# A change to a kernel

A Trainium2 kernel in raw Bass. Each change is traced through the code before it is run; then its result is given, and at the end why.

## The inputs

From the reference program:

~~~python
D_MODEL = 1024
BATCH = 1
SEQ = 512
DEPTH = 1
HEAD_DIM = D_MODEL // 16
RET_HEADS = 8
NSA_HEADS = 8
NSA_KV_GROUPS = 2
HEADS_PER_GROUP = NSA_HEADS // NSA_KV_GROUPS
RET_WIDTH = RET_HEADS * HEAD_DIM
NSA_WIDTH = NSA_HEADS * HEAD_DIM
MIX_WIDTH = RET_WIDTH + NSA_WIDTH
KV_WIDTH = NSA_KV_GROUPS * HEAD_DIM
RET_CHUNK = 128
RET_ROPE_BASE = 10000.0
NSA_ROPE_BASE = 500000.0
ROPE_DIM = HEAD_DIM // 4
CMP_BLOCK = 32
CMP_STRIDE = 16
CMP_HIDDEN = 256
SLC_BLOCK = 64
SLC_TOPK = 16
WINDOW = 512
NSA_QBLK = 64
NEG = -1e30
BIG = 1e9
EPS = 1e-6
SPLITS = (RET_WIDTH, RET_WIDTH, RET_WIDTH, RET_WIDTH, NSA_WIDTH, 6 * KV_WIDTH, 3 * NSA_HEADS, NSA_WIDTH)
PROJ_WIDTH = sum(SPLITS)
MEM_LEN = 256
CONV_CH = 512
CONV_GROUPS = 8
CONV_WIDTH = 3
MOBA_HEADS = 8
MOBA_HEAD_DIM = 64
MOBA_WIDTH = MOBA_HEADS * MOBA_HEAD_DIM
MOBA_BLOCK = 256
MOBA_TOPK = 3
MOBA_QCHUNK = 16
MEM_HEADS = 4
MEM_HEAD_DIM = 128
MEM_WIDTH = MEM_HEADS * MEM_HEAD_DIM
N_BRANCH = 3
IN_COLS = sum(IN_SPLITS)
def setup_inputs(seed=0):
    out = dict(first_inputs(seed))
    for name, value in second_inputs(seed + 1).items():
        if name != "x":
            out[name + "_2"] = value
    return out
def setup_inputs(seed=0):
    import zlib
    import numpy as np
    out = dict(_drawn_inputs(seed))
    spreads = {}
    factors = {'g_post': 2.691,
     'cmp_pe_k': 8.0,
     'cmp_pe_v': 6.545,
     'g_mix_2': 3.185,
     'b_gate_2': 8.0,
     'conv_b_2': 26.444,
     'moba_q_gain_2': 32.975,
     'moba_k_gain_2': 32.206,
     'g_mem_2': 8.0,
     'memq_gain_2': 8.0,
     'memk_gain_2': 8.0,
     'g_ffn_2': 16.209,
     'ffn_conv_b_2': 22.848}
    for name, (base, spread) in spreads.items():
        noise = np.random.default_rng([zlib.crc32(name.encode()), seed]).standard_normal(out[name].shape)
        drawn = base * np.exp(spread * noise) if base else spread * noise
        out[name] = __import__('jax').numpy.asarray(drawn.astype(out[name].dtype))
    for name, factor in factors.items():
        out[name] = (out[name] * factor).astype(out[name].dtype)
    return out
~~~

## The kernel

This version passes the check below. Parts that the changes do not touch are left out, as marked.

~~~python
from contextlib import ExitStack
import numpy as np
import concourse.bass as bass
from concourse import mybir
ALU = mybir.AluOpType
ACT = mybir.ActivationFunctionType
F32 = mybir.dt.float32
F32R = mybir.dt.float32r
BF16 = mybir.dt.bfloat16
I32 = mybir.dt.int32
AX_X = mybir.AxisListType.X
P = 128
S = 512
D = 1024
NT = S // P
H = 8
DH = 64
MEM = 256
MH, MDH = 4, 128
KT = D // P
NCMP = 31
DFF = 2816
EPS = 1e-6
NEG = -1e30
TWO_PI_A = 6.28125
TWO_PI_B = float(np.float32(np.float16(2 * np.pi - TWO_PI_A)))
TWO_PI_C = float(2 * np.pi - TWO_PI_A - TWO_PI_B)
ROUND = 12582912.0
NF_RET, NF_NSA = 32, 8
NF = NF_RET + NF_NSA
C_INV, C_VSC, C_XI, C_TRI = 0, NF, NF + 8, NF + 16
C_ID = C_TRI + P
C_DEC = C_ID + P
C_CMPB = C_DEC + 4
C_ROW = C_CMPB + NT * 32
CST = C_ROW + NT
N_CONST, N_PARAM = 5, 2
COLS = (("b_ada", 24), ("g_pre", 8), ("g_post", 8), ("b_gate", 24), ("conv_w", 12), ("conv_b", 4), ("gq", 1),
        ("gk", 1), ("gmq", 1), ("gmk", 1), ("ffw", 88), ("cpe", 32), ("ca", 8), ("cb", 8), ("cg", 8), ("eps", 1),
        ("epsg", 1))
N_COLS = sum(n for _, n in COLS[:12])
def columns(a):
    tile = lambda v: v.reshape(-1, P).T
    pair = lambda v: np.tile(v, 2)[:, None]
    parts = [tile(a["b_ada"][0]), tile(a["g_pre"][0]), tile(a["g_post"][0]), tile(a["b_gate_2"]),
             tile(a["conv_w_2"].reshape(-1)), tile(a["conv_b_2"]), pair(a["moba_q_gain_2"]),
             pair(a["moba_k_gain_2"]), a["memq_gain_2"][:, None], a["memk_gain_2"][:, None],
             tile(a["ffn_conv_w_2"].reshape(-1)), tile(a["ffn_conv_b_2"]), tile(a["cmp_pe_k"].reshape(-1)),
             tile(a["cmp_pe_v"].reshape(-1))]
    return np.ascontiguousarray(np.concatenate(parts, axis=1))
def constants():
    c = np.zeros((P, CST), np.float32)
    f = np.float32
    c[:, C_INV:C_INV + NF_RET] = np.power(f(10000.0), -np.arange(NF_RET, dtype=f) / f(NF_RET))
    c[:, C_INV + NF_RET:C_INV + NF] = np.power(f(500000.0), -np.arange(NF_NSA, dtype=f) / f(NF_NSA))
    log_g = np.log1p(-np.power(2.0, -5.0 - np.arange(H)))
    p = np.arange(P)
    c[:, C_VSC:C_VSC + H] = np.exp(-(p[:, None] + 1.0) * log_g)
    even_odd = [0, 2, 4, 6, 1, 3, 5, 7]
    c[:, C_XI:C_XI + H] = np.exp((p[:, None] + 1.0) * log_g[even_odd])
    c[:, C_TRI:C_TRI + P] = p[:, None] <= p[None, :]
    for h in range(H):
        c[(h % 2) * DH:(h % 2) * DH + DH, C_DEC + h // 2] = np.exp(P * log_g[h])
    c[:, C_ID:C_ID + P] = np.eye(P, dtype=f)
    for t in range(NT):
        for n in range(32):
            ok = (n < NCMP) & (16 * n + 31 <= t * P + p)
            c[:, C_CMPB + t * 32 + n] = np.where(ok, 0.0, NEG)
        c[:, C_ROW + t] = (t * P + p >= 31)
    return c
PANELS1 = [
    ("N1", 2560, 512), ("N2", 3072, 280), ("NQ", 2048, 512), ("RQ", 0, 512), ("RK", 512, 512),
    ("RV", 1024, 512), ("NG", 3352, 512), ("RG", 1536, 512)]
PANELS2 = [("Q", "A", 1536), ("K", "A", 2048), ("V", "A", 2560), ("QM", "A", 3072),
           ("CC", "B", 512), ("CX", "B", 1024), ("CB", "B", 0)]
GATE0 = 3584
FFN_GROUPS = [4, 4, 4, 4, 4, 2]
class Plan:
    def __init__(self):
        self.beats, self.steps, self.units, self.src = [], [], [], []
    def panel(self, name, form, cols, srcs, tiles=4, base=0, n=512, **more):
        first = len(self.beats)
        for i, s in enumerate(srcs):
            self.units.append(s)
            for j in range(tiles):
                self.beats.append(dict(name=name, form=form, u=len(self.units) - 1, j=j, n=n,
                                       first=i == 0, last=i == len(srcs) - 1,
                                       kts=[(base[i] + q, q) for q in range(4)], steps=[], mid=[],
                                       unit_first=j == 0, bank=j, **more))
        return first
    def step(self, start, mid=False, **s):
        s["k"], s["place"] = len(self.steps), (start, bool(mid))
        self.steps.append(s)
        self.beats[start]["mid" if mid else "steps"].append(s["k"])
        return s["k"]
def segments(family):
    for a in range(0, H, 4):
        for e in range(2):
            for h in (a + e, a + e + 2):
                yield [(h, 3, 0)]
                yield [(h, 0, 0), (h, 2, P)]
            yield [(a + e, 1, 0), (a + e + 2, 1, 2 * P)]
def spread(pl, todo, b, mid, last, last_mid, also=()):
    places = []
    while (b, -mid) <= (last, -last_mid):
        places.append((b, mid))
        b, mid = (b, 0) if mid else (b + 1, 1)
    free = [p for p in places if not (p[1] == 0 and (p[0], 1) in also)]
    n = 0
    for place in places:
        if place in free:
            i = free.index(place)
            while n < len(todo) and n * len(free) // len(todo) <= i:
                pl.step(place[0], mid=bool(place[1]), **todo[n])
                n += 1
        if place in also:
            pl.step(place[0], mid=bool(place[1]), **also[place])
        if pl.steps[-1]["place"] != (place[0], bool(place[1])):
            pl.step(place[0], mid=bool(place[1]), kind="nop")
def make_plan():
    pl = Plan()
    step, beats = pl.step, pl.beats
    b0 = {}
    for name, c0, n in PANELS1:
        b0[name] = pl.panel(name, "A", c0, [("w_in", 512 * i, c0, n) for i in range(2)], base=[0, 4], n=n)
    def turns(name, to, nb, last=True):
        for j in range(NT):
            b = b0[name] + 4 + j
            step(b + 1, mid=True, kind="tr", to=to, j=j, nb=nb, beat=b)
            if j < NT - 1 or last:
                step(b + 1, kind="nop")
    def nop(b, mid=True):
        step(b, mid=mid, kind="nop")
    turns("N1", "n1", 4)
    nop(b0["N2"] + 1)
    turns("N2", "n2", 2, last=False)
    nop(b0["NQ"], 0)
    step(b0["NQ"] + 1, mid=True, kind="gp", c=0)
    step(b0["NQ"] + 1, kind="gp", c=1)
    nop(b0["NQ"] + 2)
    pl.cmv = step(b0["NQ"] + 2, kind="cmv")
    nop(b0["NQ"] + 3)
    step(b0["NQ"] + 4, mid=True, kind="hid")
    step(b0["NQ"] + 4, kind="kct")
    turns("NQ", "nq", 4, last=False)
    step(b0["RQ"], kind="gates")
    nop(b0["RQ"] + 1)
    todo = [dict(kind="cmp", j=t) for t in range(NT)]
    for br in range(2):
        todo += [dict(kind="sm", fam="nsa", br=br, segs=s) for s in segments("nsa")]
    also = {}
    for name in ("RQ", "RK"):
        for j in range(NT):
            b = b0[name] + 4 + j
            also[b + 1, 1] = dict(kind="tr", to=name.lower(), j=j, nb=4, beat=b)
    spread(pl, todo, b0["RQ"] + 1, 0, b0["NG"] + 2, 0, also)
    nop(b0["NG"] + 3)
    nop(b0["NG"] + 3, 0)
    ng, rg = b0["NG"] + 4, b0["RG"]
    for i in range(NT):
        step(ng + i, mid=True, kind="ret", j=i // 2, half=i % 2)
        step(ng + i, kind="trh", src="att", j=i, kt=12, beat=ng + i, flip=0)
    nth = NT
    for i, mid, kinds in ((0, 1, ("ret",)), (0, 0, (0,)), (1, 1, ("ret",)), (1, 0, ("ret", 1)), (2, 1, ("ret",)),
                          (2, 0, (2,)), (3, 1, ("nop", "nop")), (3, 0, (3,)), (4, 1, ("nop",))):
        for kind in kinds:
            if kind == "ret":
                step(rg + i, mid=bool(mid), kind="ret", j=nth // 2, half=nth % 2)
                nth += 1
            elif kind == "nop":
                nop(rg + i, mid)
            else:
                step(rg + i, mid=bool(mid), kind="gn", j=kind)
    wo = [pl.panel("WO", "A", c, [("w_out", 512 * i, 512 * c, 512) for i in (1, 0)], base=[12, 8], c=c)
          for c in range(2)]
    for j in range(NT):
        step(wo[0] + j, kind="trh", src="ret", j=j, kt=8, beat=b0["RG"] + 4 + j)
        nop(wo[0] + j + 1)
    nop(wo[0] + 4, 0)
    for j in range(2):
        step(wo[0] + 5 + j, mid=True, kind="mnorm", j=j)
        nop(wo[0] + 5 + j, 0)
    for i in range(2):
        for half in range(2):
            step(wo[0] + 8 + i, mid=half == 0, kind="trh", src="mem", j=i, half=half, kt=4 * half)
    nop(wo[0] + 10)
    nop(wo[0] + 10, 0)
    mk = pl.panel("MK", "A", 0, [("w_mem", 512 * i, 0, 512) for i in range(2)], tiles=2, base=[0, 4])
    mv = pl.panel("MV", "A", 1, [("w_mem", 512 * i, 512, 512) for i in range(2)], tiles=2, base=[0, 4])
    w4 = wo[1] + 4
    def j1(j):
        return dict(kind="j1", j=j, beat=w4 + j)
    def j2(j):
        return dict(kind="j2", j=j, which=0)
    def th(j, half):
        return dict(kind="trh", src="x", j=j, half=half, kt=8 + 4 * half)
    def qn(j):
        return dict(kind="qn", src="MK", j=j, nh=MH, beat=mk + 2 + j)
    def tr(j):
        return dict(kind="tr", to="mk", j=j, nb=4, beat=mk + 2 + j)
    idle = dict(kind="nop")
    at, mid = w4, False
    for s in (j1(0), idle, j1(1), j2(0), j1(2), j2(1), j1(3), th(0, 0), th(0, 1), j2(2), th(1, 0), th(1, 1), j2(3),
              th(2, 0), th(2, 1), th(3, 0), th(3, 1), qn(0), tr(0), qn(1), tr(1), idle, idle):
        step(at, mid=mid, **s)
        at, mid = (at, False) if mid else (at + 1, True)
    assert at <= mv + 4
    e0 = {}
    for name, form, c0 in PANELS2:
        e0[name] = pl.panel(name, form, c0, [("w_in_2", 512 * i, c0, 512) for i in range(2)], base=[8, 12])
    for name in ("Q", "K", "QM"):
        for j in range(NT):
            b = e0[name] + 4 + j
            step(b, kind="qn", src=name, j=j, nh=MH if name == "QM" else H, beat=b)
            step(b + 1, mid=True, kind="tr", to=name, j=j, nb=4, beat=b)
        nop(b + 1, 0)
        nop(b + 2)
    branches = [("conv", 0, 0), ("mem", 2, 4), ("moba", 1, 0)]
    g0 = {}
    for i, (name, gi, base) in enumerate(branches):
        for c in range(2):
            col = GATE0 + D * gi + 512 * c
            g0[name, c] = pl.panel("G", "B", col, [("w_in_2", 512 * q, col, 512) for q in range(2)],
                                   base=[8, 12], gi=gi, c=c)
            pl.panel("B", "B", c, [("w_br_" + name, 0, 512 * c, 512)], base=[base], i=i, c=c)
    todo = []
    for t in range(NT):
        todo += [dict(kind="sm", fam="mem", segs=[(2 * a, t, 0), (2 * a + 1, t, MEM)]) for a in range(2)]
        todo += [dict(kind="nop"), dict(kind="trh", src="ymem", j=t, kt=4)]
    todo += [dict(kind="sm", fam="moba", segs=s) for s in segments("moba")]
    todo += [dict(kind="nop")] * 3
    at = g0["conv", 0] + 6
    spread(pl, todo, e0["CC"] + 1, 0, at, 0)
    todo = [dict(kind="trh", src="ymoba", j=t, kt=0) for t in range(NT)] + [dict(kind="nop")] * 2
    assert at < g0["conv", 0] + 8
    at = g0["mem", 0]
    while todo:
        step(at, **todo.pop(0))
        at += 1
    w2 = [pl.panel("WY", "A", c, [("w_o", 512 * i, 512 * c, 512) for i in range(2)], base=[4, 8], c=c)
          for c in range(2)]
    w4 = w2[1] + 4
    def th2(j):
        return [dict(kind="trh", src="x2", j=j, half=half, kt=(12, 0)[half]) for half in range(2)]
    def n2(j):
        return [dict(kind="j2", j=j, which=1, beat=w4 + j)]
    for at, mid, todo in ((0, 0, n2(0)), (1, 0, n2(1)), (2, 0, th2(0)[:1] + n2(2)),
# ... lines 248 to 250 left out
    def up(g):
        act, ch, n = (4, 8)[g % 2], sum(FFN_GROUPS[:g]), FFN_GROUPS[g] * P
        if FFN_GROUPS[g] == 4:
            for name, c0 in (("UA", 0), ("UB", DFF)):
                pl.panel(name, "B", 0, [("w_up", 512 * i, c0 + ch * P, n) for i in range(2)], base=[12, 0], ch=ch,
                         act=act)
        else:
            f = pl.panel("UX", "B", 0, [("w_up2", 512 * i, ch * P, n) for i in range(2)], base=[12, 0], ch=ch,
                         act=act, packed=True)
            for b in beats[f:]:
                b["name"] = "UA" if b["j"] < 2 else "UB"
    def down(g):
        act, ch = (4, 8)[g % 2], sum(FFN_GROUPS[:g]) * P
        if FFN_GROUPS[g] == 4:
            for c in range(2):
                pl.panel("DN", "A", c, [("w_down", ch, 512 * c, 512)], base=[act], c=c, final=False)
        else:
            pl.units.append(("w_down2", ch, 0, 0))
            for c in range(2):
                for j in range(NT):
                    beats.append(dict(name="DN", form="A", u=len(pl.units) - 1, j=j, n=512, first=True, last=True,
                                      kts=[(act + q, 2 * q + c) for q in range(2)], steps=[], mid=[], bank=j,
                                      unit_first=c == 0 and j == 0, c=c, final=True))
    up(0)
    for g in range(1, len(FFN_GROUPS)):
# ... lines 276 to 281 left out
def has(s, phase):
    kind = s["kind"]
    return phase in {
        "nop": (), "tr": ("turn", "take"), "gp": ("turn", "take"), "trh": ("turn", "take"), "cmv": ("rows",),
        "hid": ("scores", "probs", "turn", "take"), "kct": ("turn", "take"), "gates": ("probs",),
        "cmp": ("scores", "rows", "probs", "turn", "take", "values", "out"),
        "sm": ("scores", "rows", "probs", "turn", "take", "values", "out"),
        "ret": ("scores", "rows", "turn", "take", "values", "out") if s.get("j") != 3 else
        ("scores", "rows", "values", "out"),
        "gn": ("rows", "probs", "norm"), "mnorm": ("probs", "norm"), "j1": ("probs", "norm"), "j2": ("probs", "norm"),
        "qn": ("rows", "probs", "norm"),
    }[kind]
def finish_plan(pl):
    pl.count = {}
# ... lines 296 to 300 left out
        pl.count[phase] = at
# ... lines 302 to 323 left out
    pl.unit_end = {}
# ... lines 325 to 339 left out
    pl.src_of_beat = {}
    pl.src_mem = {}
# ... lines 342 to 358 left out
def kib(arena, a, n):
    return arena[:, a * 256:(a + n) * 256]
def build(nc, t_in, out):
    pl = make_plan()
    beats, steps, units, count = pl.beats, pl.steps, pl.units, pl.count
    NU = len(units)
    with ExitStack() as ctx:
        def sb(name, shape, dt=F32):
            return ctx.enter_context(nc.sbuf_tensor(name, shape, dt))
        def ps(name):
            return ctx.enter_context(nc.psum_tensor(name, [P, 512], F32))
        def sem(name):
            return ctx.enter_context(nc.semaphore(name))
        raw = sb("raw", [P, 2, 2048])
        w_hi = sb("w_hi", [P, 2, 4, 512], F32R)
        w_lo = sb("w_lo", [P, 2, 4, 512], F32R)
# ... lines 375 to 381 left out
        rope_s = sb("rope_s", [P, 5, NF])
        gp = sb("gp", [P, D])
        cols = sb("cols", [P, sum(n for _, n in COLS)])
        w2s = sb("w2s", [P, 2, 2, DH])
# ... lines 386 to 390 left out
        def view(start, size, pat=None, **kw):
            v = kib(arena, start, size)
            return v.rearrange(pat, **kw) if pat else v
# ... lines 394 to 402 left out
        cblk = view(48, 8, "p (v g n) -> p v g n", v=2, g=2)
        cmv = view(56, 8, "p (v m g n) -> p v m g n", v=2, m=16, g=2)
        kvT = view(68, 4, "p (v n) -> p v n", v=2)
        rqT = view(16, 8, "p (b n) -> p b n", b=4)
# ... lines 407 to 441 left out
        x1_dram = nc.dram_tensor("x1_scratch", [S, D], F32).ap()
        CI = {}
# ... lines 444 to 487 left out
        out_saved = sem("out_saved")
        raw_in = [sem(f"raw_in{i}") for i in range(2)]
        hi_ready = sem("hi_ready")
        lo_ready = sem("lo_ready")
        beat_done = sem("beat_done")
        scores_ready = sem("scores_ready")
# ... lines 494 to 502 left out
        evac_dve = sem("evac_dve")
        ready_dve = sem("ready_dve")
        ready_act = sem("ready_act")
        ready_pe = sem("ready_pe")
        pair_act = sem("pair_act")
        chain_dve = sem("chain_dve")
        chain_act = sem("chain_act")
        pair_n = {}
        n = 0
        for b in beats:
            if b["last"] and b["name"] in ("NG", "RG", "UA"):
                n += 1
                pair_n[b["b"]] = n
        def wait_beat(eng, b):
            eng.wait_ge(beat_done, b + 1)
        def wait_evac(eng, b):
            if beats[b]["evac"] == "act":
                eng.wait_ge(evac_act, beats[b]["evac_n"])
            else:
                eng.wait_ge(evac_dve, beats[b]["evac_n"])
        def wait_taken(eng, k):
            if has(steps[k], "norm"):
                eng.wait_ge(normed, count["norm"][k])
            elif steps[k]["kind"] == "sm":
                eng.wait_ge(taken_act, count["take_act"][k])
            else:
                eng.wait_ge(taken_dve, count["take_dve"][k])
        def in_pt(s):
            return has(s, "turn") and (s["kind"] != "trh" or s["src"] in ("ymem", "ymoba"))
        def turn_bank(s):
            return pt if in_pt(s) else sc[score_bank(s)]
        def score_bank(s):
            return (s["k"] + s.get("flip", s["kind"] == "trh")) % 2
        def wait_probs_slot(eng, k):
            if k >= 2 and steps[k - 2]["kind"] in ("sm", "cmp", "hid"):
                eng.wait_ge(turned, count["turn"][k - 2])
        def wait_region(eng, kt, upto):
            for b in reversed(beats[:upto + 1]):
                if any(a == kt for a, _ in b["kts"]):
                    wait_beat(eng, b["b"])
                    return
        writers = {}
        for s in steps:
            if s["kind"] == "trh":
                for q in range(4):
                    writers.setdefault(s["kt"] + q, []).append((s["in_beat"], "step", s["k"], s["j"]))
        for b in beats:
            if b["last"]:
                if b["name"] == "CB":
                    b["act_kt"] = 0 + b["j"]
                elif b["name"] == "B" and b["i"] == 2:
                    b["act_kt"] = (4 if b["c"] == 0 else 8) + b["j"]
                elif b["name"] == "UB":
                    b["act_kt"] = b["act"] + b["j"] - (2 if b.get("packed") else 0)
                else:
                    continue
                writers.setdefault(b["act_kt"], []).append((b["b"], "beat", b["b"], b["j"]))
        waited = {}
        def wait_activations(pe, b):
            if b["b"] < 2 * NT:
                pe.wait_ge(h_taken, b["b"] + 1)
            for kind in ("step", "beat"):
                found = [w[2] for a, _ in b["kts"] for w in writers.get(a, []) if w[0] < b["b"] and w[1] == kind and
                         (kind == "beat" or b["form"] == "B" or w[3] == b["j"])]
                if found and max(found) > waited.get(kind, -1):
                    waited[kind] = max(found)
                    if kind == "step":
                        wait_taken(pe, max(found))
                    else:
                        wait_evac(pe, max(found))
        DVE_TAB, DVE_RMS, DVE_X = 1, 2, 3
        eps_ready = sem("eps_ready")
        h_taken = sem("h_taken")
        stage_ready = sem("stage_ready")
        stage_high = sem("stage_high")
        xbank = [*pj, *sc, pt, po]
        with nc.Block() as block:
            @block.sync
            def _(sp):
                n = 0
                which = consts_in
                def load(dst, s):
                    nonlocal n
                    n += 16
                    sp.dma_start(dst, s).then_inc(which, 16)
                load(cst[:], t_in["cst"])
                load(posi[:, 0:4], t_in["positions"].rearrange("a (t p) -> p (a t)", p=P))
                load(cols[:, 0:N_COLS], t_in["cols"])
                for g in range(2):
                    load(posi[32 * g:32 * g + NCMP, 4:5],
                         t_in["positions"][0, 31:512].rearrange("(n s) -> n s", s=1)[0:481:16])
                sp.dma_start(crow, t_in["c"].broadcast_to([P, D])).then_inc(crow_in, 16)
                sp.dma_start(x0, t_in["x"].rearrange("a (t p) d -> p (a t) d", p=P)).then_inc(x_in, 16)
                ada = t_in["ada_t"].rearrange("(c m p) k -> p c m k", m=2, p=P)
                def load_ada(i):
                    sp.dma_start(ada_t[:, ada_slot[i]], ada[:, ada_chunk[i]]).then_inc(ada_in[ada_slot[i]], 16)
                for i in range(8):
                    if i >= 4:
                        sp.wait_ge(ada_used, i - 3)
                    if i == 4:
                        sp.dma_start(raw[:, 0], t_in["weights"][0]).then_inc(raw_in[0], 16)
                    if i == 7:
                        sp.dma_start(raw[:, 1], t_in["weights"][1]).then_inc(raw_in[1], 16)
                    load_ada(i)
                for i in range(8, 12):
                    if i >= 10:
                        sp.wait_ge(ada_used, 8)
                    load_ada(i)
                assert n == 16 * N_CONST
                which = params_in
                for v, kv in enumerate("kv"):
                    load(w2s[:, v], t_in["cmp_w2_" + kv].rearrange("a (m p) n -> p (a m) n", p=P))
                assert n == 16 * (N_CONST + N_PARAM)
                wst = t_in["weights"]
                with sp.Fori(1, NU // 2) as i:
                    for s in range(2):
                        sp.wait_ge(lo_ready, i * 4 - 2 + 2 * s)
                        sp.dma_start(raw[:, s], wst[bass.ds(i * 2 + s, 1)].rearrange("a p n -> p (a n)")).then_inc(
                            raw_in[s], 16)
                if NU % 2:
                    sp.wait_ge(lo_ready, 2 * NU - 4)
                    sp.dma_start(raw[:, 0], wst[NU - 1]).then_inc(raw_in[0], 16)
                for j in range(NT):
                    b = [b for b in beats if b["name"] == "DN" and b["final"] and b["c"] == 1 and b["j"] == j][0]
                    wait_evac(sp, b["b"])
                    sp.dma_start(out.rearrange("a (t p) d -> p (a t) d", p=P)[:, j], x2[:, j]).then_inc(out_saved, 16)
                sp.wait_ge(out_saved, 16 * NT)
            @block.gpsimd
            def _(pool):
                def low(s, n):
                    for half in range(2):
                        pool.wait_ge(hi_ready, n + half - 1)
                        z = slice(2 * half, 2 * half + 2)
                        nc.gpsimd.tensor_tensor(w_lo[:, s, z].rearrange("p k n -> p (k n)"),
                                                raw[:, s, 1024 * half:1024 * half + 1024],
                                                w_hi[:, s, z].rearrange("p k n -> p (k n)").bitcast(F32),
                                                ALU.subtract).then_inc(lo_ready, 1)
                def h_low(n):
                    half, j = divmod(n, NT)
                    pool.wait_ge(stage_high, n + 1)
                    kt, q = slice(4 * half, 4 * half + 4), slice(P * j, P * j + P)
                    nc.gpsimd.tensor_tensor(a_lo[:, kt, q], stage[:, n % 4], a_hi[:, kt, q].bitcast(F32),
                                            ALU.subtract).then_inc(h_taken, 1)
                h_low(0)
                low(0, 2)
                for n in range(1, NT):
                    h_low(n)
                low(1, 4)
                for n in range(NT, 2 * NT):
                    h_low(n)
                with pool.Fori(1, NU // 2) as i:
                    for s in range(2):
                        low(s, i * 4 + 2 + 2 * s)
                if NU % 2:
                    low(0, 2 * NU)
            @block.tensor
            def _(pe):
                for n in range(2 * NT):
                    half, j = divmod(n, NT)
                    pe.wait_ge(ready_act, j + 3)
                    for q in range(4):
                        mm = pe.transpose(xbank[n][:, P * q:P * q + P],
                                          x0[:, j, 512 * half + P * q:512 * half + P * q + P], ident)
                    mm.then_inc(ready_pe, 1)
                def projection(b):
                    if b["unit_first"]:
                        pe.wait_ge(lo_ready, 2 * b["u"] + 1)
                    if b["first"]:
                        if b["bank_prev"] is not None:
                            if beats[b["bank_prev"]]["name"] in ("NG", "RG"):
                                pe.wait_ge(pair_act, pair_n[b["bank_prev"]])
                            else:
                                wait_evac(pe, b["bank_prev"])
                    wait_activations(pe, b)
                    s = b["u"] % 2
                    n = b["n"]
                    dst = pj[b["bank"]][:, 0:n] if b["form"] == "A" else pj[b["bank"]][:]
                    last = len(b["kts"]) - 1
                    for i, (a, q) in enumerate(b["kts"]):
                        if i == (last + 1) // 2:
                            for k in b["mid"]:
                                step(k)
                        if b["unit_first"] and q == 2:
                            pe.wait_ge(lo_ready, 2 * b["u"] + 2)
                        if b["form"] == "A":
                            st = (a_hi[:, a, P * b["j"]:P * b["j"] + P], a_lo[:, a, P * b["j"]:P * b["j"] + P])
                            mv = (w_hi[:, s, q, 0:n], w_lo[:, s, q, 0:n])
                        else:
                            st = (w_hi[:, s, q, P * b["j"]:P * b["j"] + P], w_lo[:, s, q, P * b["j"]:P * b["j"] + P])
                            mv = (a_hi[:, a], a_lo[:, a])
                        for z, (x, y) in enumerate(((0, 0), (0, 1), (1, 0))):
                            mm = pe.matmul(dst, st[x], mv[y], start=b["first"] and i == 0 and z == 0,
                                           stop=b["last"] and i == last and z == 2)
                    mm.then_inc(beat_done, 1)
                bank_user = {}
                def wait_score_bank(k):
                    n = score_bank(steps[k])
                    p = bank_user.get(n)
                    if p is not None:
                        if steps[p]["kind"] == "trh":
                            wait_taken(pe, p)
                        elif has(steps[p], "probs"):
                            pe.wait_ge(probs_ready, count["probs"][p])
                        else:
                            pe.wait_ge(rows_ready, count["rows"][p])
                    else:
                        pe.wait_ge(h_taken, 2 * NT)
                    bank_user[n] = k
                def heads(s, h):
                    if s["fam"] == "mem":
                        return (slice(0, P), qmT[:, h], kmT[:, h], vm[:, :, MDH * h:MDH * h + MDH])
                    p = slice(DH * (h % 2), DH * (h % 2) + DH)
                    if s["fam"] == "moba":
                        return p, qT[:, h // 2], kT[:, h // 2], vmo[:, :, DH * h:DH * h + DH]
                    g = h // 4
                    v = (vsel, vwin)[s["br"]]
                    return p, nqT[:, h // 2], ncT[:, 2 * s["br"] + g], v[:, :, DH * g:DH * g + DH]
                def ready_inputs(k):
                    s = steps[k]
                    to = {"nsa": "nq", "mem": "QM", "moba": "QM"}.get(s.get("fam")) or {"cmp": "nq", "ret": "rk"}[
                        s["kind"]]
                    wait_taken(pe, max(p for p in range(k) if steps[p].get("to") == to))
                    names = {"sm": {"nsa": "NQ", "moba": "V", "mem": "MV"}.get(s.get("fam")), "ret": "RV",
                             "cmp": "NQ"}.get(s["kind"])
                    bb = [b for b in beats if b["name"] == names and b["last"]][-1]
                    wait_evac(pe, bb["b"])
                def scores(k):
# ... lines 730 to 734 left out
                    if s["kind"] == "hid":
                        pe.wait_ge(rows_ready, count["rows"][pl.cmv])
                        pe.wait_ge(w1_in, 32)
                        for v in range(2):
                            for m in range(2):
                                o = (2 * v + m) * 64
                                for q in range(16):
                                    mm = pe.matmul(dst[:, o:o + 64], w1[:, v, q, P * m:P * m + P],
                                                   cmv[:, v, q].rearrange("p g n -> p (g n)"),
                                                   start=q == 0, stop=q == 15)
                    elif s["kind"] == "cmp":
                        ready_inputs(k)
                        for c in range(H // 2):
                            mm = pe.matmul(dst[:, 64 * c:64 * c + 64], nqT[:, c, P * s["j"]:P * s["j"] + P],
                                           kcT[:, c // 2].rearrange("p e n -> p (e n)"), start=True, stop=True)
                    elif s["kind"] == "ret":
                        ready_inputs(k)
                        p = slice(DH * s["half"], DH * s["half"] + DH)
                        q = slice(P * s["j"], P * s["j"] + P)
                        for c in range(4):
                            mm = pe.matmul(dst[:, P * c:P * c + P], rkT[p, c, q], rqT[p, c, q], start=True,
                                           stop=True)
                    else:
                        ready_inputs(k)
                        for h, t, o in s["segs"]:
                            p, q, kk, _ = heads(s, h)
                            n = MEM if s["fam"] == "mem" else P * (t + 1)
                            mm = pe.matmul(dst[:, o:o + n], q[p, P * t:P * t + P], kk[p, 0:n], start=True,
                                           stop=s["fam"] == "mem")
                            if s["fam"] != "mem":
                                mm = pe.matmul(dst[:, o + n - P:o + n], idb[:], maskb[:], start=False, stop=True)
                    mm.then_inc(scores_ready, 1)
                def turn(k):
# ... lines 768 to 773 left out
                    else:
                        for p in range(k - 1, -1, -1):
                            if in_pt(steps[p]):
                                wait_taken(pe, p)
                                break
                    if kind == "gp":
                        pe.wait_ge(ready_dve, DVE_X)
                        for q in range(4):
                            mm = pe.matmul(pt[:, P * q:P * q + P], gate[:, 4 * s["c"] + q], ident, start=True,
                                           stop=True)
                    elif kind == "tr":
                        for p in range(k - 1, k - 4, -1):
# ... lines 786 to 826 left out
                    elif kind == "ret":
                        e = DH * s["half"]
                        for c in range(4):
                            z = slice(P * c + e, P * c + e + DH)
                            mm = pe.matmul(pt[e:e + DH, DH * c:DH * c + DH], rk[:, s["j"], z], rv[:, s["j"], z],
                                           start=True, stop=True)
                    else:
                        pe.wait_ge(probs_ready, count["probs"][k])
# ... lines 835 to 841 left out
                def values(k):
# ... lines 843 to 851 left out
                    if s["kind"] == "ret":
# ... lines 853 to 857 left out
                        for c in range(4):
                            d = po[:, DH * c:DH * c + DH]
                            if s["j"]:
                                pe.matmul(d, rqT[e:e + DH, c, P * s["j"]:P * s["j"] + P],
                                          Rst[e:e + DH, s["j"] % 2, c], start=True, stop=False)
                            mm = pe.matmul(d, pret[:, s["nth"] % 4, P * c:P * c + P],
                                           rv[:, s["j"], P * c + e:P * c + e + DH], start=s["j"] == 0, stop=True)
                    elif s["kind"] == "cmp":
                        wait_taken(pe, k)
                        for g in range(2):
                            mm = pe.matmul(po[:, 256 * g:256 * g + 256], probT[:, k % 2, P * g:P * g + P],
                                           vbd[:, g].rearrange("p r n -> p (r n)"), start=True, stop=True)
                    else:
                        wait_taken(pe, k)
# ... lines 872 to 881 left out
                def step(k):
                    scores(k)
                    if k >= 3:
                        values(k - 3)
                    if k >= 2:
                        turn(k - 2)
# ... lines 888 to 892 left out
            def _(act):
                marks = {}
                def link(ins):
                    marks["c"] = marks.get("c", 0) + 1
                    ins.then_inc(chain_act, 1)
                    act.wait_ge(chain_act, marks["c"])
                def done(ins, s, key):
                    marks[key] = marks.get(key, 0) + 1
                    ins.then_inc(s, 1)
                    act.wait_ge(s, marks[key])
                A = nc.scalar.activation
                def high(u, half):
                    if half == 0:
                        act.wait_ge(raw_in[u % 2], 16 * (u // 2 + 1))
                        if u >= 2:
                            wait_beat(act, pl.unit_end[u - 2])
                    done(A(w_hi[:, u % 2, 2 * half:2 * half + 2].rearrange("p k n -> p (k n)"),
                           raw[:, u % 2, 1024 * half:1024 * half + 1024], ACT.Copy), hi_ready, "hi")
                act.wait_ge(crow_in, 16)
                done(A(crow, crow, ACT.Silu), ready_act, "r")
# ... lines 913 to 989 left out
                def take(k):
                    s = steps[k]
                    if s["kind"] not in ("sm", "trh"):
                        return
                    act.wait_ge(turned, count["turn"][k])
                    if s["kind"] == "trh":
                        wait_region(act, s["kt"], s["in_beat"] - s["mid"])
                        done(A(a_hi[:, s["kt"]:s["kt"] + 4, P * s["j"]:P * s["j"] + P],
                               turn_bank(s)[:].rearrange("p (b n) -> p b n", b=4), ACT.Copy), high_taken, "h")
                        return
                    done(A(probT[:, k % 2], pt[:], ACT.Copy), taken_act, "t")
                def step(k):
                    probs(k)
                    if k >= 2:
                        take(k - 2)
                        s = steps[k - 2]
                        if s["kind"] == "tr" and s["to"] == "n1" and s["j"] == NT - 1:
                            wait_taken(act, k - 2)
                            for l in range(2):
                                for g in range(2):
                                    act.dma_start(cblk[DH * l:DH * l + DH, :, g, 0:S - l],
                                                  kvT[DH * g:DH * g + DH, :, l:S]).then_inc(gather_in, 16)
                last_nsa = max(s["k"] for s in steps if s.get("fam") == "nsa")
                for b in beats:
                    if b["unit_first"] and b["u"] >= 1 and b["u"] + 1 < NU:
                        high(b["u"] + 1, 0)
                    for k in b["mid"]:
                        step(k)
                    if b["unit_first"] and b["u"] >= 1 and b["u"] + 1 < NU:
                        high(b["u"] + 1, 1)
                    name = b["name"]
                    if name == "N2" and b["last"] and b["j"] == 0:
                        act.wait_ge(ada_used, 11)
                        for v, kv in enumerate("kv"):
                            act.dma_start(w1[:, v], t_in["cmp_w1_" + kv].rearrange("a (m p) n -> p (a m) n", p=P)
                                          ).then_inc(w1_in, 16)
                    if b["last"]:
# ... lines 1027 to 1071 left out
                    if name == "RG" and b["last"] and b["j"] == 3:
                        last_ret = max(s["k"] for s in steps if s["kind"] == "ret")
                        act.wait_ge(out_taken, count["out"][last_ret])
                        act.dma_start(g_mem_row, t_in["g_mem_2"].rearrange("(a d) -> a d", a=1).broadcast_to([P, D])
                                      ).then_inc(gmem_in, 16)
                        act.dma_start(memr, t_in["mem_2"].rearrange("a (t p) d -> p (a t) d", p=P)).then_inc(mem_in, 16)
                    if name == "WO" and b["first"] and b["c"] == 0 and b["j"] == 0:
                        p = max(s["k"] for s in steps if s["kind"] == "trh" and s["src"] == "att")
                        wait_taken(act, p)
                        act.dma_start(g_row, t_in["g_mix_2"].rearrange("(a d) -> a d", a=1).broadcast_to([P, D])
                                      ).then_inc(grow_in, 16)
                    if name == "WY" and b["first"] and b["c"] == 0 and b["j"] == 0:
                        act.dma_start(g_row, t_in["g_ffn_2"].rearrange("(a d) -> a d", a=1).broadcast_to([P, D])
                                      ).then_inc(grow_in, 16)
                    if name == "WO" and b["last"] and b["c"] == 0 and b["j"] == 0:
                        wait_evac(act, max(q["b"] for q in beats if q["name"] == "RG"))
                        act.dma_start(x1, t_in["x"].rearrange("a (t p) d -> p (a t) d", p=P)).then_inc(xres_in, 16)
                    if name == "MV" and b["last"] and b["j"] == 1:
                        p = max(s["k"] for s in steps if s["kind"] == "j1")
# ... lines 1091 to 1097 left out
            def _(dve):
                V = nc.vector
                marks = {}
                def link(ins):
                    marks["c"] = marks.get("c", 0) + 1
                    ins.then_inc(chain_dve, 1)
                    dve.wait_ge(chain_dve, marks["c"])
                def done(ins, s, key):
                    marks[key] = marks.get(key, 0) + 1
                    ins.then_inc(s, 1)
                    dve.wait_ge(s, marks[key])
                def split(kt, q, value, s, key):
                    link(V.tensor_copy(a_hi[:, kt, q], value))
                    done(V.tensor_tensor(a_lo[:, kt, q], value, a_hi[:, kt, q].bitcast(F32), ALU.subtract), s, key)
# ... lines 1112 to 1134 left out
                def adaln(i):
                    s, c = ada_slot[i], ada_chunk[i]
                    dve.wait_ge(ada_in[s], 16 * ada_slot[:i + 1].count(s))
                    for m in range(2):
                        col = CI[("cb", "ca", "cg")[c // 4]][:, 2 * (c % 4) + m:2 * (c % 4) + m + 1]
                        ins = V.tensor_tensor_reduce(out=ada_t[:, s, m], in0=ada_t[:, s, m], in1=crow,
                                                     scale=1.0, scalar=0.0, op0=ALU.mult, op1=ALU.add,
                                                     accum_out=col)
                    done(ins, ada_used, "ada")
# ... lines 1144 to 1166 left out
                def gate_chunk(i):
                    adaln(i)
                    if i == 11:
                        link(V.tensor_tensor(CI["cg"], CI["cg"], CI["b_ada"][:, 16:24], ALU.add))
                        link(V.tensor_tensor(CI["cg"], CI["cg"], CI["g_post"], ALU.mult))
                        link(V.tensor_copy(gate, CI["cg"].unsqueeze(2).broadcast_to([P, KT, P])))
                        link(V.memset(kcT.rearrange("p g e n -> p (g e n)"), 0.0))
                        done(V.memset(vbd.rearrange("p g r n -> p (g r n)"), 0.0), ready_dve, "r")
                def rotate(dst, s, nh, w, half, c, sn, scale_first=None):
                    a = s[:, :, 0:2 * half].rearrange("p h (t f) -> p h t f", t=2)
                    n = nh * 2 * half
                    np_ = s.shape[0]
                    bc = c.unsqueeze(1).unsqueeze(1).broadcast_to([np_, nh, 2, half])
                    bs = sn.unsqueeze(1).unsqueeze(1).broadcast_to([np_, nh, 2, half])
                    tc_ = tmp[0:np_, 0, 0:n].rearrange("p (h t f) -> p h t f", h=nh, t=2)
                    ts_ = tmp[0:np_, 1, 0:n].rearrange("p (h t f) -> p h t f", h=nh, t=2)
                    V.tensor_tensor(tc_, a, bc, ALU.mult)
                    link(V.tensor_tensor(ts_, a, bs, ALU.mult))
                    V.tensor_tensor(dst[:, :, 0:half], tc_[:, :, 0], ts_[:, :, 1], ALU.subtract)
                    return V.tensor_tensor(dst[:, :, half:2 * half], ts_[:, :, 0], tc_[:, :, 1], ALU.add)
                def h3(ap, w):
                    return ap.rearrange("p (h d) -> p h d", d=w)
                def src_slot(b):
                    s = pl.src_of_beat[b["b"]]
                    if s["slot_prev"] is not None:
                        dve.wait_ge(turned, count["turn"][s["slot_prev"]])
                    return src[:, s["slot"]], s["slot"]
                def evacuate(b):
# ... lines 1195 to 1200 left out
                    def e(ins):
                        done(ins, evac_dve, "e")
# ... lines 1203 to 1210 left out
                    elif name == "N2":
# ... lines 1212 to 1217 left out
                        e(V.tensor_copy(glog[:, j], bank[:, 256:280]))
                    elif name == "NQ":
                        t, _ = src_slot(b)
                        link(V.tensor_copy(t, bank[:]))
# ... lines 1222 to 1290 left out
                def rows(k):
# ... lines 1292 to 1295 left out
                    if kind == "sm":
                        dve.wait_ge(scores_ready, count["scores"][k])
                        for i, (h, t, o) in enumerate(s["segs"]):
                            n = MEM if s["fam"] == "mem" else P * (t + 1)
                            ins = V.tensor_reduce(nmax[:, k % 4, i:i + 1], sc[k % 2][:, o:o + n], AX_X, ALU.max,
                                                  negate=True)
                        done(ins, rows_ready, "s")
                    elif kind == "cmp":
# ... lines 1304 to 1311 left out
                    elif kind == "ret":
# ... lines 1313 to 1318 left out
                        done(V.tensor_tensor(pret[:, s["nth"] % 4].rearrange("p (h n) -> p h n", h=4),
                                             sc[k % 2][:].rearrange("p (h n) -> p h n", h=4),
                                             tri.unsqueeze(1).broadcast_to([P, 4, P]), ALU.mult), rows_ready, "s")
                    elif kind == "cmv":
                        dve.wait_ge(gather_in, 64)
                        dve.wait_ge(turned, count["turn"][max(p for p in range(k) if steps[p]["kind"] == "gp")])
                        link(V.memset(cmv.rearrange("p v m g n -> p (v m g) n")[:, :, NCMP:32], 0.0))
                        for v in range(2):
                            for g in range(2):
                                for a in range(2):
                                    blk = cblk[:, v, g].rearrange("p (n m l) -> p m n l", m=8, l=2)
                                    ins = V.tensor_tensor(
                                        cmv[:, v, 8 * a:8 * a + 8, g, 0:NCMP], blk[:, :, a:a + NCMP, 0],
                                        cpe[:, v, 8 * a:8 * a + 8].unsqueeze(2).broadcast_to([P, 8, NCMP]), ALU.add)
                        done(ins, rows_ready, "s")
# ... lines 1334 to 1386 left out
                def take(k):
# ... lines 1388 to 1391 left out
                    def f(ins):
                        done(ins, taken_dve, "t")
# ... lines 1394 to 1396 left out
                    p4 = pt[:].rearrange("p (b n) -> p b n", b=4)
                    if kind == "gp":
                        f(V.tensor_copy(gp[:, 512 * s["c"]:512 * s["c"] + 512], pt[:]))
                    elif kind == "tr":
                        to = s["to"]
# ... lines 1402 to 1449 left out
                def normalise(k):
# ... lines 1451 to 1463 left out
                    elif kind == "j1":
# ... lines 1465 to 1468 left out
                        y = yo[:, s["j"]]
                        link(V.scalar_tensor_tensor(y, y, rms, gp[:], ALU.mult, ALU.mult))
                        done(V.tensor_tensor(x1[:, s["j"]], x1[:, s["j"]], y, ALU.add), normed, "n")
                    elif kind == "j2":
# ... lines 1473 to 1486 left out
                def step(k):
                    if k >= 1:
                        normalise(k - 1)
                    if k >= 2 and steps[k - 2]["kind"] == "cmp":
                        dve.wait_ge(probs_ready, count["probs"][k - 2])
                        link(V.reduce_sum((rs8, rs8_odd)[k % 2],
                                          prob[:, k % 2, 0:256].rearrange("p (h n) -> p h n", h=H), axis=AX_X))
                    rows(k)
                    if k >= 3:
                        outputs(k - 3)
                    if k >= 2:
                        take(k - 2)
                for b in beats:
# ... lines 1500 to 1504 left out
                    if b["name"] == "N2" and b["first"] and b["j"] < 3:
                        gate_chunk(8 + b["j"])
                    if b["name"] == "NQ" and b["first"] and b["j"] == 0:
                        gate_chunk(11)
def pack(unit, w):
    name, r, c, n = unit
    u = np.zeros((P, 4, 512), np.float32)
    if name == "w_up2":
        for i, c0 in enumerate((c, DFF + c)):
            u[:, :, n * i:n * i + n] = w["w_up"][r:r + 512, c0:c0 + n].reshape(4, P, n).transpose(1, 0, 2)
    elif name == "w_down2":
        u[:] = w["w_down"][r:r + 2 * P].reshape(2, P, 2, 512).transpose(1, 0, 2, 3).reshape(P, 4, 512)
    else:
        u[:, :, 0:n] = w[name][r:r + 512, c:c + n].reshape(4, P, n).transpose(1, 0, 2)
    return u.reshape(P, 2048)
_INS = ["x", "c", "positions", "cmp_w1_k", "cmp_w2_k", "cmp_w1_v", "cmp_w2_v", "mem_2", "g_mem_2",
        "g_mix_2", "g_ffn_2"]
def kernel(**inputs):
    import concourse.bacc as _bacc
    from concourse.bass_utils import run_bass_kernel_spmd as _run
    a = {k: np.asarray(v) for k, v in inputs.items()}
    w = {"w_in": a["w_in"][0], "w_out": a["w_out"][0], "w_mem": a["w_mem_kv_2"], "w_in_2": a["w_in_2"],
         "w_br_conv": a["w_br_conv_2"], "w_br_mem": a["w_br_mem_2"], "w_br_moba": a["w_br_moba_2"],
         "w_o": a["w_o_2"], "w_up": a["w_up_2"], "w_down": a["w_down_2"]}
    arrays = {k: np.ascontiguousarray(a[k]) for k in _INS}
    arrays["weights"] = np.stack([pack(u, w) for u in make_plan().units])
    arrays["ada_t"] = np.ascontiguousarray(a["w_ada"][0].T)
    arrays["cols"] = columns(a)
    arrays["cst"] = constants()
    nc = _bacc.Bacc("TRN2", target_bir_lowering=False, num_devices=1)
    t_in = {}
    named = {}
    for name, v in arrays.items():
        named[f"in_{name}"] = v
        t_in[name] = nc.dram_tensor(f"in_{name}", v.shape, mybir.dt.from_np(v.dtype), kind="ExternalInput").ap()
    out = nc.dram_tensor("out", (1, S, D), F32, kind="ExternalOutput").ap()
    with nc.allow_non_contiguous_dma(reason="small per-channel columns"):
        build(nc, t_in, out)
    r = _run(nc, [named], core_ids=[0])
    return r.results[0]["out"]
~~~

## The check

Each version is built for the chip and then run in the instruction-level simulator with its race detector on. The run must end, and the outputs must be finite and agree with the reference within bounds. A version can fail by a data race, a semaphore race, a deadlock, NaN or inf, wrong values, a read of memory that it has not written, or a refusal by the build. The simulator fills memory that was never written with NaN and refuses most reads of bytes that still belong to an earlier tile.

## Change 1, to the kernel above

~~~diff
--- before.py
+++ after.py
@@ -135,11 +135,11 @@
     nop(b0["N2"] + 1)
     turns("N2", "n2", 2, last=False)
     nop(b0["NQ"], 0)
-    step(b0["NQ"] + 1, mid=True, kind="gp", c=0)
-    step(b0["NQ"] + 1, kind="gp", c=1)
-    nop(b0["NQ"] + 2)
-    pl.cmv = step(b0["NQ"] + 2, kind="cmv")
-    nop(b0["NQ"] + 3)
+    nop(b0["NQ"] + 1)
+    step(b0["NQ"] + 1, kind="gp", c=0)
+    step(b0["NQ"] + 2, mid=True, kind="gp", c=1)
+    nop(b0["NQ"] + 2, 0)
+    pl.cmv = step(b0["NQ"] + 3, mid=True, kind="cmv")
     step(b0["NQ"] + 4, mid=True, kind="hid")
     step(b0["NQ"] + 4, kind="kct")
     turns("NQ", "nq", 4, last=False)
@@ -605,7 +605,9 @@
                         sp.dma_start(raw[:, 1], t_in["weights"][1]).then_inc(raw_in[1], 16)
                     load_ada(i)
                 for i in range(8, 12):
-                    if i >= 10:
+                    if i == 10:
+                        sp.wait_ge(lo_ready, 2)
+                        sp.dma_start(raw[:, 0], t_in["weights"][2]).then_inc(raw_in[0], 16)
                         sp.wait_ge(ada_used, 8)
                     load_ada(i)
                 assert n == 16 * N_CONST
@@ -614,7 +616,9 @@
                     load(w2s[:, v], t_in["cmp_w2_" + kv].rearrange("a (m p) n -> p (a m) n", p=P))
                 assert n == 16 * (N_CONST + N_PARAM)
                 wst = t_in["weights"]
-                with sp.Fori(1, NU // 2) as i:
+                sp.wait_ge(lo_ready, 4)
+                sp.dma_start(raw[:, 1], wst[3]).then_inc(raw_in[1], 16)
+                with sp.Fori(2, NU // 2) as i:
                     for s in range(2):
                         sp.wait_ge(lo_ready, i * 4 - 2 + 2 * s)
                         sp.dma_start(raw[:, s], wst[bass.ds(i * 2 + s, 1)].rearrange("a p n -> p (a n)")).then_inc(
~~~

### Trace

1. The hunks in order.
- Hunk 1 (`make_plan`): the steps around `b0["NQ"]` become nop, gp0, gp1, nop, cmv, in place of gp0, gp1, nop, cmv, nop. This touches `gp`, `gate`, `pt`, `cmv`, `cblk`, and the counts of `turned`, `taken_dve`, `rows_ready`.
- Hunk 2 (`sync`): at i == 10 the load of `weights[2]` into `raw[:, 0]` is issued behind `lo_ready >= 2`. The `ada_used >= 8` wait follows it and is no longer repeated at i == 11.
- Hunk 3 (`sync`): `wst[3]` into `raw[:, 1]` is peeled behind `lo_ready >= 4`, and the `Fori` starts at 2.

2. Are the step numbers still in execution order? Call the nop at the end of beat NQ number K.
- Old: K+1 gp0 (NQ+1 mid), K+2 gp1 (NQ+1 end), K+3 nop (NQ+2 mid), K+4 cmv (NQ+2 end), K+5 nop (NQ+3 mid), K+6 hid (NQ+4 mid), K+7 kct.
- New: K+1 nop (NQ+1 mid), K+2 gp0 (NQ+1 end), K+3 gp1 (NQ+2 mid), K+4 nop (NQ+2 end), K+5 cmv (NQ+3 mid), K+6 hid, K+7 kct.

Both have seven steps at the same seven places. Each beat runs `mid` before `steps`, so order holds. Every later k is unchanged, so `k % 2` score banks, `k % 4` slots and `k % 2` prob slots do not move.

3. Does `pt` stay ordered? At PE step K+1, `turn(K-1)` handles the last n2 transpose, as before. gp0 is turned at PE step K+4. It first waits for the take of the previous `in_pt` step, K-1, which DVE performs in its step K+1. gp1 is turned at PE step K+5 and waits for gp0's take, which DVE performs in its step K+4 through `take(k - 2)`. gp1's take falls in DVE step K+5. The hid turn falls at PE step K+8 and waits for that take. Each take precedes the turn that depends on it.

4. Can PE and DVE block each other around cmv? DVE step K+5 runs `rows(cmv)`, which has `dve.wait_ge(turned, count["turn"][max(p ... "gp")])`. That p is K+3. Its turn is in PE step K+5, and that turn needs only gp0's take from DVE step K+4, already behind DVE. PE must also reach NQ+3 mid. Its bank wait there is for N2's last tile, and `evacuate` for that beat comes earlier in the DVE program. `take(gp1)` comes after `rows(cmv)` in the same DVE step, and nothing before PE's gp1 turn needs it. The old distance between gp1 and cmv was also two, so no cycle appears.

5. Is `gate` written before gp0 reads it? `turn` has `pe.wait_ge(ready_dve, DVE_X)` with DVE_X = 3. `gate_chunk(11)` ends in `done(..., ready_dve, "r")` at NQ's first beat. The PE read moves one half-beat later, to NQ+2 end, and the wait is still in the gp branch. Could cmv overwrite `gate` if they alias? The view line for `gate` is left out, but the `turned` wait in the cmv rows covers gp1, the later of the two reads, and PE matmuls complete in program order as the Trainium skill's tensor page states ("TensorE: Matmul & The Clock Gate"). That possible alias is covered either way.

6. hid now directly follows cmv. Does it read `cmv` too early? `scores(hid)` has `pe.wait_ge(rows_ready, count["rows"][pl.cmv])`, and `pl.cmv` is set from the new step. DVE produces it in step K+5, and DVE's step K+6 is not needed for it. `rows(cmv)` also waits for `gather_in >= 64`: four DMAs of 16, issued by ACT after n1's last take, long before NQ. The full count is what proves landing. `w1_in >= 32` is untouched.

7. Do other rules look at the neighbours? `wait_probs_slot`, if called for hid, would look at K+4: formerly cmv, now nop, neither in ("sm", "cmp", "hid"). `wait_score_bank` is driven by steps with scores and by `trh` turns outside `pt`, and gp, cmv and nop are neither. The `range(k - 1, k - 4, -1)` search in the "tr" branch is partly left out. Its first NQ use, k = K+8, sees kct, hid and cmv where it saw kct, hid and nop; what it does with them is not printed. `has` gives cmv only "rows" and no "norm". `finish_plan` numbering is not printed in full, yet it works from the step list and no phase was added.

8. SP hunk: can `lo_ready >= 2` wait on something still behind it in the SP queue? `lo_ready` 1 and 2 come from pool `low(0, 2)`, which follows `h_low(0)` (`stage_high >= 1`) and needs `hi_ready` 1 and 2. `hi_ready` needs `raw_in[0]` = 16, and `weights[0]` was issued at i == 4. `stage_high` needs x, consts and the modulation columns. c//4 in `adaln` makes eight chunks cb/ca and four cg, and the DVE calls `gate_chunk(8 + j)` only at N2 and 11 at NQ, so indices 8–11 are the gate chunks. Indices 0–7 were all issued before the new wait. The normalising lines are left out, but `g_post` and `gate` take the cg columns. No need for chunks 10 or 11 before unit 0's low part is visible.

9. Can ada chunk 10 then arrive too late? `adaln(10)` is called at N2 tile 2, after N1's eight beats, which need `lo_ready` up to 4. Pool `low(1, 4)` needs `weights[1]` (issued at i == 7) and `h_low(1..3)`. None needs chunk 10. ACT's `wait_ge(ada_used, 11)` at N2 last j == 0 is met by chunks 8, 9 and 10, with SP held only by `lo_ready` 2 and `ada_used` 8. Dropping the wait at i == 11 loses nothing: SP already passed the same monotone threshold at i == 10.

10. Buffer and semaphore safety for `raw`. At `lo_ready >= 2` both halves of slot 0 have been read by Pool, and Pool waited for `hi_ready` 1 and 2, so ACT's reads are finished too. The second DMA on `raw_in[0]` is issued only after ACT saw 16, so the two increments never overlap in flight. This meets the Trainium skill's DMA warning about two in-flight DMAs sharing a semaphore. `raw[:, 1]` with `lo_ready >= 4` is identical in form.

11. Loop totals. Old trip i = 1: waits 2 and 4, units 2 and 3. The peeled lines do just those. New trip i = 2: waits 6 and 8, units 4 and 5. A middle trip i = 10: waits 38 and 40, units 20 and 21. The last is NU//2 − 1 as before, and the tail for odd NU is unchanged. `raw_in` for unit u still reaches 16·(u//2+1). `wst[3]` is [128, 2048], as `raw[:, 1]`. The counter n changes only in `load`, so both asserts hold at 80 and 112.

12. Weighing. No fault was met. The riskiest new access is the early write of `weights[2]` into `raw[:, 0]`, closed by `sp.wait_ge(lo_ready, 2)`. Next is cmv immediately before hid, closed by the `rows_ready` wait on `pl.cmv`. The remaining doubt lies in left-out lines of `finish_plan` and `turn`. The forecast is that the version should pass.

Verdict before the run: it passes the check (chance of passing: 91 in 100).

### Result

The version passed the check.

## Why change 1 passed

A near version deadlocked:

~~~text
DeadlockException: Deadlock detected!
simulate(): machine quiescent with 16 timeline(s) still parked — deadlock:
  core 0 I-11506: parked on SemWait { wait: SyncWait { sync_type: semaphore, id: 124, ant_name: Some("lo_ready"), wait_mode: sem_ge_reg, wait_value: None, wait_reg: Some("SP_tmp_91") }, receive_overhead_ns: 0 }
  core 0 I-158: parked on SemWait { wait: SyncWait { sync_type: semaphore, id: 123, ant_name: Some("hi_ready"), wait_mode: sem_ge_reg, wait_value: None, wait_reg: Some("Pool_tmp_155") }, receive_overhead_ns: 35 }
[cut]
~~~

From that version to this one:

~~~diff
--- before.py
+++ after.py
@@ -139,6 +139,6 @@
     step(b0["NQ"] + 1, kind="gp", c=0)
     step(b0["NQ"] + 2, mid=True, kind="gp", c=1)
-    pl.cmv = step(b0["NQ"] + 2, kind="cmv")
-    nop(b0["NQ"] + 3)
+    nop(b0["NQ"] + 2, 0)
+    pl.cmv = step(b0["NQ"] + 3, mid=True, kind="cmv")
     step(b0["NQ"] + 4, mid=True, kind="hid")
     step(b0["NQ"] + 4, kind="kct")
~~~

The place that could break is the spacing of `gp` c=1 and `cmv`. DVE's `step(k)` calls `rows(k)` before `take(k - 2)`, and the `cmv` rows wait for `turned` of the last `gp`. PE turns that step at its own k + 2, after waiting for the take of the previous `pt` user, `gp` c=0.

Number the nop that closes beat NQ as K. In the near version `gp` stands at K+2 and K+3, and `cmv` at K+4. In DVE step K+4, `rows` waits for the turn of K+3. PE makes that turn only after the take of K+2, which is the last call of the same DVE step. This is a cycle. Here `nop(b0["NQ"] + 2, 0)` puts `cmv` at K+5, so DVE has finished the take of K+2 in step K+4. The passing kernel had `gp` at K+1 and K+2 and `cmv` at K+4, also two apart.

The message names only SP on `lo_ready` and Pool on `hi_ready`. These are likely downstream: with PE stopped, ACT's `wait_beat` in `high` holds, `hi_ready` stops, and Pool and SP follow. The DVE and PE pair is not in the printed part. Both versions share the SP edits, so these did not cause the hang. The rule comes from the code.

On a chip. No chip run of this version is shown, and a pass in the simulator leaves that open.

The trace in hindsight. Step 4 decided it: it places gp0's take in DVE step K+4, "already behind DVE", before `rows(cmv)` in K+5, and it notes the distance of two. The near version has distance one and hangs, which confirms that reasoning. Recounted: `hid` stays at K+6, the first peeled waits are 2 and 4, trip i = 2 waits for 6 and 8, trip i = 10 for 38 and 40, and the asserts hold at 80 and 112.

Steps 5, 7 and 8 rested in part on left-out lines: the `gate` view, the "tr" search and `finish_plan`, and the order of the ada chunks. The pass settles these for the simulator. Step 12 ranked the `raw` load above the `cmv` placement, though the near version broke at the latter.

To carry over. When steps move in a software-pipelined plan whose consumer runs `rows(k)` before `take(k - 2)`, check that every take needed by the turn that `rows(k)` waits for belongs to an earlier step of that engine; a distance of one instead of two can close a cycle.
